# A change to a kernel

A Trainium2 kernel in raw Bass. Each change is traced through the code before it is run; then its result is given, and at the end why.

## The inputs

From the reference program:

~~~python
D_MODEL = 1024
BATCH = 1
SEQ = 512
DEPTH = 2
CHUNK = 64
Q_BLOCK = 128
N_A_LAYERS = DEPTH // 2
N_B_LAYERS = DEPTH - N_A_LAYERS
A_HEADS = 8
A_HEAD_DIM = D_MODEL // (2 * A_HEADS)
B_HEADS = 16
B_HEAD_DIM = D_MODEL // B_HEADS
LEFT_CHUNKS = 8
BAND_CHUNKS = LEFT_CHUNKS + 1
MAX_REL_DIST = 256
D_FF = -(-8 * D_MODEL // (3 * 256)) * 256
ROPE_THETA = 10000.0
LN_EPS = 1e-5
SUBLN_EPS = 1e-5
DEEPNORM_ALPHA = (2 * DEPTH) ** 0.25
DEEPNORM_BETA = (8 * DEPTH) ** -0.25
N_META = 16
EPS = 1e-6
HG_HEADS = 4
HG_DIM = 128
HG_WIDTH = HG_HEADS * HG_DIM
RET_HEADS = 4
RET_DK = 32
RET_DV = 64
RET_QK_WIDTH = RET_HEADS * RET_DK
RET_V_WIDTH = RET_HEADS * RET_DV
ROPE_BASE = 10000.0
LRU_WIDTH = 256
LRU_BLOCKS = 4
LRU_BLOCK = LRU_WIDTH // LRU_BLOCKS
LRU_CONV = 4
LRU_C = 8.0
D_MIX = HG_WIDTH + RET_V_WIDTH + LRU_WIDTH
IN_COLS = sum(IN_SIZES)
IN_SPLITS = tuple(int(s) for s in np.cumsum(IN_SIZES)[:-1])
D_FF_2 = 2816
FFN_CONV = 3
_drawn_inputs = setup_inputs
def setup_inputs(seed=0):
    out = dict(first_inputs(seed))
    for name, value in second_inputs(seed + 1).items():
        if name != "x":
            out[name + "_2"] = value
    return out
def setup_inputs(seed=0):
    import zlib
    import numpy as np
    out = dict(_drawn_inputs(seed))
    spreads = {}
    factors = {'a_subln_g': 4.776,
     'b_rel_bias': 4.545,
     'hg_lb_logits_2': 8.0,
     'hg_norm_g_2': 4.875,
     'ret_norm_g_2': 6.869,
     'lru_gate_a_b_2': 64.0,
     'lru_gate_i_b_2': 33.25,
     'norm_ffn_g_2': 2.955,
     'ffn_conv_b_2': 5.587,
     'final_norm_g_2': 8.014,
     'lru_conv_b_2': 5.985}
    for name, (base, spread) in spreads.items():
        noise = np.random.default_rng([zlib.crc32(name.encode()), seed]).standard_normal(out[name].shape)
        drawn = base * np.exp(spread * noise) if base else spread * noise
        out[name] = __import__('jax').numpy.asarray(drawn.astype(out[name].dtype))
    for name, factor in factors.items():
        out[name] = (out[name] * factor).astype(out[name].dtype)
    return out
~~~

## The kernel

This version passes the check below. Parts that the changes do not touch are left out, as marked.

~~~python
import math
from contextlib import ExitStack
import numpy as np
import concourse.bass as bass
from concourse import mybir
D = 1024
T = 528
META = 16
FF = 2816
NF = FF // 128
ALPHA = 4.0 ** 0.25
RAW = 2
# ... lines 13 to 19 left out
def mixer_column(name):
    base = {"hq": 0, "hf": 512, "v": 1024, "hg": 1536, "rq": 2048, "rk": 2176, "rv": 2304, "rg": 2560, "lx": 2816, "ly": 3072}
# ... lines 22 to 26 left out
    u, at = 3, 0
# ... lines 28 to 91 left out
    at, n = {}, 0
# ... lines 93 to 95 left out
        at[name] = n
        n += k
    return at, n
CI, CM, CG, CB, CPA, CPR, CE = 0, 128, 256, 384, 512, 640, 768
# ... lines 100 to 111 left out
        self.engine, self.n, self.passed = engine, 0, {}
    def wait_ge(self, sem, value):
        if self.passed.get(id(sem), 0) < value:
            self.engine.wait_ge(sem, value)
            self.passed[id(sem)] = value
    def up(self, *event):
        self.n += 1
        if self.counts.counted:
            assert self.counts.value[event] == (self.sem, self.n), event
        else:
            assert event not in self.counts.value, event
            self.counts.value[event] = (self.sem, self.n)
        return self.sem, 1
# ... lines 125 to 145 left out
        self.at = 0
# ... lines 147 to 154 left out
        for _ in range(n):
            self.slot()
    def finish(self):
        for w in self.works:
            for _ in w[0]:
                pass
# ... lines 161 to 166 stand in the diff
    a = 1024 * p + 248
    return [(a, 0, 264), (a + 264, 264, T)]
def rope_slots(g):
    return (15, 23, 31, 39) if g else (30, 32, 34, 39)
def attention_steps(g):
    return 34 if g == 3 else 48
# ... lines 173 to 180 left out
HV = [(META, 264), (264, T)]
def tokens(s):
    first = (META - 2 if s == 6 else META) if s >= 6 else 0
    return [(first, 264), (264, T)]
# ... lines 185 to 191 left out
def in_bank(b, c0, c1):
    return 512 * b + c0 - META, c0, c1
NAT = [(META + 128 * i, META + 128 * i + 128) for i in range(4)]
NAT5 = [(0, META)] + NAT
def build(nc, wts, xT, mT, pp, cst, cstm, tA, tR, causal, biasT, gates, out, spill):
    F = mybir.dt.float32
# ... lines 198 to 206 left out
    with ctx:
# ... lines 208 to 211 left out
        X = sb("X", [128, 8, T])
        XH = sb("XH", [128, 8, T], R)
        XL = sb("XL", [128, 8, T], R)
# ... lines 215 to 218 left out
        C = sb("C", [128, CN])
        rstd = sb("rstd", [128, T])
# ... lines 221 to 223 left out
        TM = sb("tmp", [128, 4, T])
        tmp = [TM[:, i, :] for i in range(4)]
        P = ctx.enter_context(nc.psum_tensor("P", [128, 4096], F))
# ... lines 227 to 247 left out
        SQ = sb("SQ", [128, 6, T], F, ph)
        ph.close()
        GHH = sb("GHH", [128, NF, T], R, ph)
        GHL = sb("GHL", [128, NF, T], R, ph)
        ph.close()
        GH = sb("GH", [128, 8, T], R, ph)
        GL = sb("GL", [128, 8, T], R, ph)
        VI = sb("VI", [128, 5, 512], F, ph)
        VR = sb("VR", [128, 5, 256], F, ph)
        maskw = sb("masks", [128, 216], mybir.dt.int32, ph)
        rmask = sb("rmask", [128, 128], F, ph)
        tab = sb("tab", [128, 4, T], F, ph)
        gw = sb("gw", [128, 4, 128], F, ph)
        hA, hB, hK = (sb(n, [128, T], F, ph) for n in ("hA", "hB", "hK"))
        Qs, Gs, QAs, KBs = ([sb(f"{n}{i}", [128, T], F, ph) for i in range(2)] for n in ("hQ", "hG", "hQA", "hKB"))
        KT = sb("KT", [128, 512], F, ph)
        S = sb("S", [128, 4, 128], F, ph)
        SC = sb("SC", [128, 512], F, ph)
        SD = sb("SD", [128, 144], F, ph)
# ... lines 267 to 270 left out
        masks = maskw[:, :].bitcast(U8).rearrange("p (l c) -> p l c", l=6)
        scd = SC[:, :].rearrange("p (j c) -> p j c", c=128)
        Xf = X[:, :, :].rearrange("p k t -> p (k t)")
        LX = [Xf[:, (T + 3) * n:(T + 3) * (n + 1)] for n in range(2)]
        la, li = (X[:, 3, :], X[:, 5, :]), (X[:, 4, :], tmp[3])
        lth = [LX[n][:, 0:T] for n in range(2)]
# ... lines 277 to 281 left out
        pe_done, act_done, dve_done, pool_done = (semaphore(n + "_done") for n in ("pe", "act", "dve", "pool"))
# ... lines 283 to 291 left out
        at = Counts()
        pe, act, dve, pool, sp = (Line(at, s) for s in (pe_done, act_done, dve_done, pool_done, None))
        ident = C[:, CI:CI + 128]
# ... lines 295 to 302 left out
        C1 = slice(META, T)
# ... lines 304 to 307 left out
        def bank(b, n=512):
            return P[:, 512 * b:512 * b + n]
        def pair_bank(p):
            return P[:, 1024 * p + 248:1024 * p + 248 + T]
# ... lines 312 to 327 left out
        def half(src, sz, c0):
            return src[:, c0:T].rearrange("p (n h s) -> p n h s", h=2, s=sz)
        def sp_program(nc, e):
# ... lines 331 to 353 left out
            for hf, (a, b) in enumerate(HV):
                for m in range(0, 8, 2):
                    sp.wait_ge(*at("final", m + 1, hf))
                    nc.sync.dma_start(out[:, m:m + 2, a - META:b - META], X[:, m:m + 2, a:b]).then_inc(out_stored[m % 4 // 2], 16)
            for i in range(2):
                sp.wait_ge(out_stored[i], 64)
        def pool_program(nc, e):
# ... lines 361 to 370 left out
            nc.gpsimd.dma_start(X[:, :, 0:META], mT).then_inc(meta_loaded, 16)
# ... lines 372 to 382 left out
            for l in range(2):
# ... lines 384 to 400 left out
                pool.wait_ge(*at("ht", l, 0))
                nc.gpsimd.memset(hB[:, :], 1.0).then_inc(*pool.up("hB", l, 1))
                for h in range(2, 4):
                    pool.wait_ge(*at("ht", l, h - 1))
# ... lines 405 to 409 left out
        def pe_program(nc, e):
# ... lines 411 to 419 left out
            def part(u, k, segs, xh, xl, kx, c0, start, stop, loose=False):
                s = u % NS
                for i, (wb, xb) in enumerate(((WL, xh), (WH, xl), (WH, xh))):
                    for a, x0, x1 in segs:
                        ins = nc.tensor.matmul(P[:, a:a + x1 - x0], wb[:, s, 128 * k:128 * k + 128],
                                               xb[:, kx, x0 - c0:x1 - c0], start=start and i == 0, stop=stop and i == 2,
                                               skip_group_check=loose)
# ... lines 427 to 489 left out
            def wide_tokens(u, p, event, slot):
                pe.wait_ge(*at("wlo", u))
                for j, (b, tiles) in enumerate(((2 * p, NAT[0:2]), (2 * (1 - p), [(0, META)]), (2 * p + 1, NAT[2:4]))):
                    take(b)
                    for k in range(8):
                        if k == 4:
                            pe.wait_ge(*at("wlo", u + 1))
                        for n, (c0, c1) in enumerate(tiles):
                            o = P[0:c1 - c0, 512 * b + 256 * n:512 * b + 256 * n + 256]
                            for i, (xb, wb) in enumerate(((XL, WH), (XH, WL), (XH, WH))):
                                ins = nc.tensor.matmul(o, xb[:, k, c0:c1], wb[:, (u + k // 4) % NS, 256 * (k % 4):256 * (k % 4) + 256],
                                                       start=n == 0 and k == 0 and i == 0, stop=k == 7 and i == 2,
                                                       skip_group_check=True)
# ... lines 503 to 509 left out
            def values_of(layer, g, u, slot):
                pe.wait_ge(*at("wlo", u))
                pe.wait_ge(*at("wlo", u + 1))
                for b in range(2):
                    take(b)
                    for k in range(8):
                        for n in range(2):
                            c0, c1 = NAT[2 * b + n]
                            o = P[:, 512 * b + 256 * n:512 * b + 256 * n + 256]
                            for i, (xb, wb) in enumerate(((XL, WH), (XH, WL), (XH, WH))):
                                ins = nc.tensor.matmul(o, xb[:, k, c0:c1], wb[:, (u + k // 4) % NS, 256 * (k % 4):256 * (k % 4) + 256],
                                                       start=n == 0 and k == 0 and i == 0, stop=k == 7 and i == 2,
                                                       skip_group_check=True)
# ... lines 523 to 618 left out
            def layer_norm(s, tiles, us, xh, xl, c0):
# ... lines 620 to 646 left out
                def beside(m, kt):
                    if last == 2:
                        if m == 6 and kt == 3:
                            mean(0)
                        elif m == 7 and kt == 2:
                            var(0, *range(8))
                    elif kt == 3:
                        mean(0)
                    elif kt == 11:
# ... lines 656 to 676 left out
                def between(phase, k):
                    if s == 3:
                        if phase == 0 and k in (1, 2):
                            var(1, 2 * k + 2, 2 * k + 3)
                        elif phase == 1 and k % 4 == 3:
                            sums(1, *range(k - 3, k + 1))
                    elif phase == 0:
                        if k == 2:
                            mean(1)
                        elif k >= 4:
# ... lines 687 to 693 left out
            def out_and_norm(s, u, work, oh, ol, ev):
                more = 0 if s else 2
                out_first(u, work, oh, ol, range(6), [one(n) for n in range(more)] + [one(ln_bank(s, i)) for i in range(3)], (ev,), META, s, more)
                def tiles(i, r):
                    if i < 3:
                        finish_tile(u + more + i, r, oh, ol, (6, 7), (ev,), META)
                    elif i < 3 + more:
                        pe.wait_ge(*at("wlo", u + 2 + i))
                        for k in range(2):
                            ins = part(u + 2 + i, k, r, oh, ol, 6 + k, META, k == 0, k == 1)
                        ins.then_inc(*pe.up("unit", u + 2 + i))
                    else:
                        tile(u + more + i, r, oh, ol, c0=META)
                return layer_norm(s, tiles, ((u + more + 6,), (u + more + 7,)), oh, ol, META)
# ... lines 708 to 718 left out
            def feed_forward(l, between):
# ... lines 720 to 729 left out
                return layer_norm(1 + 2 * l, lambda m, r: down(UD, m, r, HH, HL, "hl", l, META), (range(UD + 21, UD + 24),), HH, HL, META)
# ... lines 731 to 820 left out
                        take(b)
                        half_tile(s, m, hf, us[m - 8 + last], pair_of(m % 3, s)[hf], xh, xl, 0, beside if hf and m == 8 - last else None)
                        give((b,), ("res", s, m, hf))
                def between(phase, k):
                    if phase == 0 and k == 3:
                        sums(1)
                return between if s < 7 else sums(1)
# ... lines 828 to 850 stand in the diff
                    c, o = META + 128 * j, 2048 + 128 * j
                    nc.tensor.matmul(P[0:64, o + 64:o + 128], KBs[0][:, c:c + 64], QAs[0][:, c + 64:c + 128],
                                     start=(j == 0), stop=False, skip_group_check=True)
                for j in range(4):
                    for b in (0, 64):
                        c, o = META + 128 * j + b, 2048 + 128 * j + b
                        ins = nc.tensor.matmul(P[b:b + 32, o + 32:o + 64], KBs[1][:, c:c + 32], QAs[1][:, c + 32:c + 64],
# ... lines 858 to 871 stand in the diff
                take(4)
                v = slice(128 * h, 128 * h + 128)
                nc.tensor.matmul(P[:, 2048:2176], KT[0:16, 384:512], VI[0:16, 0, v], start=True, stop=False, skip_group_check=True)
                for j in range(3):
                    ins = nc.tensor.matmul(P[:, 2176 + 128 * j:2304 + 128 * j], KT[:, 128 * j:128 * j + 128], VI[:, 1 + j, v],
                                           start=False, stop=(j == 2), skip_group_check=True)
                ins.then_inc(*pe.up("hkv", l, h))
# ... lines 879 to 881 left out
                pe.wait_ge(*at("hsc", l, h))
                pe.wait_ge(*at("hd1", l, h, 7))
                take(6, 7)
                o = 1024 * 3 + 248
                nc.tensor.matmul(P[:, o:o + META], VI[0:16, 0, v], SD[0:16, 128:144], start=True, stop=False, skip_group_check=True)
                for j in range(4):
                    c0 = META + 128 * j
# ... lines 889 to 895 stand in the diff
                yield
                pe.wait_ge(*at("hsq", l, h))
                take(4, 5)
                ones_sum(ones_head, tmp[2], two(2), True, True).then_inc(*pe.up("hms", l, h))
                give((4, 5), ("hln", l, h))
                for _ in range(5):
                    yield
# ... lines 903 to 920 left out
            def ret_scores(l):
# ... lines 922 to 928 left out
                for n in range(2):
# ... lines 930 to 935 left out
                    for j in range(4):
                        c = META + 128 * j
                        for hf in range(2):
                            rows = slice(64 * n + 32 * hf, 64 * n + 32 * hf + 32)
                            o = 512 * (6 + hf) + 128 * j
                            ins = nc.tensor.matmul(P[:, o:o + 128], RK[rows, c:c + 128], RQ[rows, c:c + 128],
                                                   start=(j == 0), stop=(j == 3), skip_group_check=True)
# ... lines 943 to 947 left out
                nc.tensor.transpose(P[0:16, 2944:3072], RK[:, 0:16], ident)
                for j in range(3):
                    ins = nc.tensor.transpose(P[:, 2560 + 128 * j:2688 + 128 * j], RK[:, META + 128 * j:META + 128 * j + 128], ident)
# ... lines 951 to 953 left out
            def ret_values(l):
                pe.wait_ge(*at("rkt", l))
                pe.wait_ge(*at("rv", l, 2))
                for i in range(2):
                    take(5)
                    for j in (2 * i, 2 * i + 1):
                        o = 2560 + 256 * (j % 2)
                        k, v = (KTr[:, 128 * j - 128:128 * j], VR[:, j, :]) if j else (KTr[0:16, 384:512], VR[0:16, 0, :])
                        ins = nc.tensor.matmul(P[:, o:o + 256], k, v, start=(j % 2 == 0), stop=(j % 2 == 1), skip_group_check=True)
# ... lines 963 to 966 left out
                for n in range(2):
# ... lines 968 to 971 left out
                    for hf in range(2):
                        hh, s0 = 2 * n + hf, 64 * hf
                        nc.tensor.matmul(P[s0:s0 + 64, o:o + META], VR[:, 0, 64 * hh:64 * hh + 64], SMr[:, hh, :],
                                         start=True, stop=False, skip_group_check=True)
                    for j in range(4):
                        c0 = META + 128 * j
                        for a, b in segments(c0, c0 + 128):
                            for hf in range(2):
                                hh, s0 = 2 * n + hf, 64 * hf
                                nc.tensor.matmul(P[s0:s0 + 64, o + a:o + b], VR[:, 1 + j, 64 * hh:64 * hh + 64],
                                                 SCr[:, hh, a - META:b - META], start=(a == 264), stop=False, skip_group_check=True)
                            for hf in range(2):
                                hh, s0 = 2 * n + hf, 64 * hf
                                rows = slice(32 * hh, 32 * hh + 32)
                                ins = nc.tensor.matmul(P[s0:s0 + 64, o + a:o + b], Sr[rows, j, 64 * hh:64 * hh + 64], RQ[rows, a:b],
                                                       start=False, stop=True, skip_group_check=True)
# ... lines 988 to 1007 left out
            def mixer(l, between):
# ... lines 1009 to 1011 left out
                for n, name in enumerate(("hf", "hq", "hg")):
# ... lines 1013 to 1055 left out
        def act_program(nc, e):
            act.begin(e)
            done = [0]
            def high_half(a):
                nc.scalar.activation(WH[:, 0, a:a + 512], raw[:, 0, a:a + 512], ACT.Copy).then_inc(*act.up(*(("whi", 0) if a else ("whi0",))))
            def highs(upto):
                while done[0] <= min(upto, NU - 1):
# ... lines 1063 to 1068 left out
                    nc.scalar.activation(WH[:, u % NS, 0:length(u)], raw[:, u // 2 % RAW, a:a + length(u)], ACT.Copy
                                         ).then_inc(*act.up("whi", u))
            def pair_a(p):
                for n in range(10):
                    i, lane = n // 2, n % 2
                    b0, ke = 2 + 2 * lane, 128 * (n // 2 + 1)
                    if n < 8:
# ... lines 1076 to 1079 left out
                        elif p:
# ... lines 1081 to 1086 left out
                    if n >= 2:
# ... lines 1088 to 1091 left out
                        nc.scalar.activation(turned(aTs[lane], i),
                                             bank(6, 128 * i + 128).rearrange("p (j c) -> p j c", c=128), ACT.Copy
# ... lines 1094 to 1107 left out
                for lane in range(2):
                    act.wait_ge(*at("anorm", p, lane))
                    nc.scalar.activation(OH[:, 2 * p + lane, :], tmp[lane][:, 0:512], ACT.Copy).then_inc(*act.up("oh", 2 * p + lane))
                    yield
            def layer_a():
# ... lines 1113 to 1116 left out
                def high_part(g, k):
                    for n, at_k in enumerate(rope_slots(g)):
                        if k == at_k + 1:
# ... lines 1120 to 1122 left out
                            nc.scalar.activation(AH[g % 2][:, n, :], rope_buffers(g, n)[0], ACT.Copy).then_inc(*act.up("ah", g, n))
                for g in range(4):
                    work = Weave(48, (pair_a(g - 1), 26)) if g else Weave(48)
                    for n in range(4):
# ... lines 1127 to 1135 left out
                        nc.scalar.activation(rope_buffers(g, n)[0], bank(bank_a(g, n)), ACT.Copy, scale=0.125 if n < 2 else 1.0
# ... lines 1137 to 1141 left out
                    for b in range(2):
# ... lines 1143 to 1146 left out
                        for n in (2 * b, 2 * b + 1):
                            nc.scalar.activation(VN[:, n, vc:vc + 256], v_psum(n), ACT.Copy).then_inc(*act.up("v", 0, g, n))
                    highs(U + 6 * g + 5 + NS)
                    work.finish()
            def layer_norm(s, ver, units, last):
# ... lines 1152 to 1162 left out
                def root(hf):
                    a, b = HV[hf]
                    act.wait_ge(*at("var", s, 7, hf))
                    nc.scalar.activation(rstd[:, a:b], bank(var_bank(hf))[:, a - META:b - META], ACT.Ln, bias=eps5).then_inc(*act.up("ln", s, hf))
# ... lines 1167 to 1177 left out
                if s == 3:
# ... lines 1179 to 1185 left out
                    for m in range(8):
# ... lines 1187 to 1190 left out
                        elif m == 3:
                            highs(top + 3)
                        elif m == 4:
# ... lines 1194 to 1200 left out
                for m in range(8):
# ... lines 1202 to 1204 left out
                    elif m == 3:
                        highs(top + 4 - last)
                    elif m >= 5:
# ... lines 1208 to 1228 left out
            def feed(s, m, hf):
                a, b = tokens(s)[hf]
                act.wait_ge(*at("rnm", s, m, hf))
                nc.scalar.activation(XH[:, m, a:b], tmp[m % 4][:, a:b], ACT.Copy).then_inc(*act.up("xh", s + 1, m, hf))
            def feed_forward(l):
                U = first[f"f{l}"]
                for n in range(2 * NF):
# ... lines 1236 to 1238 left out
                    elif n == 0:
# ... lines 1240 to 1246 left out
                    if n % 2:
                        act.wait_ge(*at("mul", l, m))
                        nc.scalar.activation(HH[:, m, :], tmp[m % 4][:, 0:512], ACT.Copy).then_inc(*act.up("hh", l, m))
# ... lines 1250 to 1257 left out
            def group_b(g):
                for n in range(10):
# ... lines 1260 to 1269 left out
                    for hf in range(2):
                        if n >= 2:
# ... lines 1272 to 1275 left out
                            nc.scalar.activation(turned(aTB[lane][hf], i),
                                                 bank(bank_t(g, hf), 128 * i + 128).rearrange("p (j c) -> p j c", c=128), ACT.Copy
                                                 ).then_inc(*act.up("bT", g, n - 2, hf))
                    yield
                for lane in range(2):
                    act.wait_ge(*at("bpv", g, lane))
                    nc.scalar.activation(OH2[:, 2 * g + lane, :], bank(3 + 2 * lane), ACT.Copy).then_inc(*act.up("oh2", 2 * g + lane))
                    yield
            def layer_b():
# ... lines 1285 to 1287 left out
                for g in range(4):
                    for n in range(4):
# ... lines 1290 to 1296 left out
                        nc.scalar.activation(BH[g % 2][:, n, :], bank(bank_a(g, n)), ACT.Copy, scale=0.125 if n < 2 else 1.0
# ... lines 1298 to 1304 left out
                    for b in range(2):
                        work.slots(8)
                        act.wait_ge(*(at("unit", U + 6 * g + 5) if b else at("vhalf", 1, g)))
                        for n in (2 * b, 2 * b + 1):
                            nc.scalar.activation(VB[:, n, vc:vc + 256], v_psum(n), ACT.Copy).then_inc(*act.up("v", 1, g, n))
# ... lines 1310 to 1318 left out
            def residual(s, units, last):
# ... lines 1320 to 1347 left out
                for m in range(8):
# ... lines 1349 to 1353 left out
                    elif m == 4:
# ... lines 1355 to 1358 left out
            def hgrn(l, h):
                for _ in range(7):
                    yield
                act.wait_ge(*at("hc", l, h, 4))
                if h:
                    act.wait_ge(*at("hpv", l, h - 1))
                else:
                    act.wait_ge(*at("hz1", l))
# ... lines 1367 to 1383 stand in the diff
                if h:
                    act.wait_ge(*at("gl", l, h - 1))
                nc.scalar.activation(tmp[2], pair_bank(3), ACT.Square).then_inc(*act.up("hsq", l, h))
                nc.scalar.activation(QAs[0][:, :], pair_bank(3), ACT.Copy).then_inc(*act.up("ho", l, h))
                yield
                act.wait_ge(*at("hms", l, h))
                nc.scalar.preload_act_table_set("natural_log_exp_and_others")
# ... lines 1391 to 1397 left out
                nc.scalar.activation(GH[:, h, :], tmp[2], ACT.Copy).then_inc(*act.up("gh", l, h))
# ... lines 1399 to 1424 left out
            def lru_gate(l):
                for n in range(2):
                    act.wait_ge(*at("la7", l, n))
                    nc.scalar.activation(GH[:, 6 + n, :], hseq[n], ACT.Copy).then_inc(*act.up("gh", l, 6 + n))
                    yield
                yield
            def ret_scores(l):
# ... lines 1432 to 1434 left out
                nc.scalar.activation(KTr[:, 0:384], P[:, 2560:2944], ACT.Copy).then_inc(*act.up("rkt0", l))
                nc.scalar.activation(KTr[0:16, 384:512], P[0:16, 2944:3072], ACT.Copy).then_inc(*act.up("rkt", l))
                yield
            def ret_values(l):
                yield
                yield
                for n in range(2):
                    act.wait_ge(*at("rpv", l, n))
                    nc.scalar.activation(ro[n], pair_bank(3), ACT.Copy).then_inc(*act.up("ro", l, n))
# ... lines 1444 to 1454 left out
            def ret_gate(l):
                for n in range(2):
                    act.wait_ge(*at("rgm", l, n))
                    nc.scalar.activation(GH[:, 4 + n, :], ro[n], ACT.Copy).then_inc(*act.up("gh", l, 4 + n))
                    yield
                yield
            def mixer(l):
                U = first[f"m{l}"]
                def hf(u, p, h):
                    act.wait_ge(*at("unit", u))
                    if h:
                        act.wait_ge(*at("hp", l, h - 1, -1))
                    nc.scalar.activation(tmp[0], pair_bank(p), ACT.Sigmoid).then_inc(*act.up("hf0", l, h))
                    nc.scalar.activation(tmp[1], pair_bank(p), ACT.Sigmoid, scale=-1.0).then_inc(*act.up("hf", l, h))
# ... lines 1469 to 1475 stand in the diff
                    if h >= 2:
                        act.wait_ge(*at("hn2", l, h - 2))
                    nc.scalar.activation(Gs[h % 2][:, :], pair_bank(p), ACT.Silu).then_inc(*act.up("hg", l, h))
                def lx(u, p, n):
                    act.wait_ge(*at("unit", u))
                    act.wait_ge(spilled, 16 * (l + 1))
                    act.wait_ge(*at("lx0", l, n))
                    nc.scalar.activation(LX[n][:, 3:T + 3], pair_bank(p), ACT.Copy).then_inc(*act.up("lx", l, n))
                def raw_head(name):
                    def evict(u, p, n):
                        act.wait_ge(*at("unit", u))
                        act.wait_ge(*at("la5", l, 1))
                        nc.scalar.activation(rraw[n], pair_bank(p), ACT.Copy).then_inc(*act.up(name, l, n))
# ... lines 1489 to 1493 left out
                def ly(u, p, n):
                    act.wait_ge(*at("unit", u))
                    act.wait_ge(*at("hp", l, 3, -1))
                    nc.scalar.activation(tmp[n], pair_bank(p), ACT.Gelu_apprx_tanh).then_inc(*act.up("ly", l, n))
                def wide(name, u, p, slots):
                    dst, c = {"v0": (VI, 0), "v1": (VI, 256), "rv": (VR, 0)}[name]
                    for j, (b, n) in enumerate(((2 * p, 1), (2 * (1 - p), 0), (2 * p + 1, 3))):
                        works.slots(4 if j == 1 else 8)
                        act.wait_ge(*(at("unit", u + 1) if j == 2 else at(name, l, "part", j)))
                        if j == 1:
                            act.wait_ge(*at("vr0", l))
                            nc.scalar.activation(dst[0:META, 0, c:c + 256], P[0:META, 512 * b:512 * b + 256], ACT.Copy
                                                 ).then_inc(*act.up(name, l, j))
                        else:
                            nc.scalar.activation(dst[:, n:n + 2, c:c + 256], bank(b).rearrange("p (n c) -> p n c", c=256), ACT.Copy
                                                 ).then_inc(*act.up(name, l, j))
                evicts = {"hf": hf, "hq": hq, "hg": hg, "lx": lx, "rq": raw_head("rq"), "rk": raw_head("rk"), "rg": rg, "ly": ly}
                for n, evict in enumerate((hf, hq, hg)):
# ... lines 1512 to 1527 left out
            def conv_glu(l):
                U = first[f"g{l}"]
                a0, a1 = tokens(4 + 2 * l)[0][0], tokens(5 + 2 * l)[0][0]
                for n in range(2 * NF):
# ... lines 1532 to 1546 left out
                    else:
                        act.wait_ge(*at("gmul", l, m))
                        nc.scalar.activation(GHH[:, m, a1:], tmp[2 * m % 4][:, a1:], ACT.Copy).then_inc(*act.up("ghh", l, m))
# ... lines 1550 to 1558 left out
            for k in range(8):
                act.wait_ge(x_loaded[k], 16)
                nc.scalar.activation(XH[:, k, C1], X[:, k, C1], ACT.Copy).then_inc(*act.up("xh", 0, k))
# ... lines 1562 to 1579 left out
        def dve_program(nc, e):
# ... lines 1581 to 1641 left out
            def layer_a():
# ... lines 1643 to 1656 left out
                for g in range(4):
                    work = Weave(48, (pair_a(g - 1), 26)) if g else Weave(48)
                    for k in range(0 if g else 24, 48):
# ... lines 1660 to 1662 left out
                        for n, at_k in enumerate(rope_slots(g)):
                            if k == at_k:
                                rotate(g, n)
                            elif k == at_k + 3:
# ... lines 1667 to 1669 left out
            def layer_norm(s, ver, tiles, last):
                order = tile_order(s)
                for i, us in enumerate(tiles[:8 - last]):
# ... lines 1673 to 1683 left out
                    elif s in (0, 2):
# ... lines 1685 to 1702 left out
                def res(m, hf):
                    a, b = HV[hf]
                    x, pb = X[:, m, a:b], bank(HALF_BANK[m, hf])[:, a - META:b - META]
# ... lines 1706 to 1715 left out
                def centre(hf, *ms):
                    a, b = HV[hf]
                    pb = bank(mean_bank(s, hf))[:, a - META:b - META]
# ... lines 1719 to 1764 left out
                for m in range(10):
# ... lines 1766 to 1773 left out
                    elif 5 <= m < 9:
# ... lines 1775 to 1864 left out
            def group_b(g):
                def biased(n):
# ... lines 1867 to 1869 left out
                    both = X[:, k:k + 2, META:META + ke]
                    dve.wait_ge(*at("bs", g, n))
                    for hf in range(2):
# ... lines 1873 to 1876 left out
                        elif g:
# ... lines 1878 to 1907 left out
            def layer_b():
# ... lines 1909 to 1918 left out
                for g in range(4):
                    work = Threads((group_b(g), 33, 3, attention_steps(g)))
                    for k in range(attention_steps(g)):
# ... lines 1922 to 1924 left out
                        elif k == 4:
                            lows(U + 6 * g + 3 + NS)
                        elif g == 3 and k == 18:
                            lows(U + 23 + NS)
                        elif g < 3 and k > 16:
                            if k % 8 == 1 and k > 17:
                                low_part(g + 1, k // 8 - 3)
                            elif k % 8 == 2:
# ... lines 1933 to 1943 left out
            def output_tail(U, work):
                for k in range(30):
# ... lines 1946 to 1948 left out
                    elif k in (8, 14):
# ... lines 1950 to 1984 left out
            def hgrn(l, h):
                lbv = lbvs[l]
                Q, K, A, B = Qs[h % 2], hK, hA, hB
                def prep(lev):
                    b, sz, c0 = lev % 2, 1 << lev, 0 if lev < 4 else META
                    qa, kb = QAs[b], KBs[b]
                    Av, Bv, Qv, Kv, QAv, KBv = (half(x, sz, c0) for x in (A, B, Q, K, qa, kb))
                    if lev == 0:
                        dve.wait_ge(*at("hq", l, h))
                        dve.wait_ge(*at("hB", l, h))
                        dve.wait_ge(*at("hp", l, h, -1))
                        if h:
                            dve.wait_ge(*at("hn1", l, h - 1))
                    if lev >= 2:
                        dve.wait_ge(*at("hs", l, h, lev - 2))
                    if lev:
                        dve.wait_ge(*at("hA", l, h, lev - 1))
                    if lev < 2 and h == 0:
                        nc.vector.tensor_tensor(qa[:, :], Q[:, :], A[:, :], ALU.mult).then_inc(*dve.up("hd1" if lev else "hp", l, h, lev))
                    else:
                        nc.vector.tensor_tensor(QAv[:, :, 1, :], Qv[:, :, 1, :], Av[:, :, 1, :], ALU.mult
                                                ).then_inc(*dve.up("hd1" if lev else "hp", l, h, lev))
                    if h == 0 and 0 < lev < 3:
                        nc.vector.tensor_tensor(kb[:, :], K[:, :], B[:, :], ALU.mult).then_inc(*dve.up("hp", l, h, lev))
                    elif lev:
                        nc.vector.tensor_tensor(KBv[:, :, 0, :], Kv[:, :, 0, :], Bv[:, :, 0, :], ALU.mult).then_inc(*dve.up("hp", l, h, lev))
                    nb = (T - c0) // (2 * sz)
                    ea = Av[:, :, 1, sz - 1:sz].broadcast_to([128, nb, sz])
                    dve.wait_ge(*at("hp", l, h, lev))
                    nc.vector.tensor_tensor(Bv[:, :, 0, :], Bv[:, :, 0, :], ea, ALU.mult).then_inc(*dve.up("hBl", l, h, lev))
                    eb = Av[:, :, 0, sz - 1:sz].broadcast_to([128, nb, sz])
                    dve.wait_ge(*at("hBl", l, h, lev))
# ... lines 2017 to 2023 stand in the diff
                    dve.wait_ge(*at("hst", l, h - 1, 3))
                nc.vector.tensor_scalar(A[:, :], tmp[0], lbv[:, 4 + h:5 + h], lbv[:, h:h + 1], ALU.mult, ALU.add
                                        ).then_inc(*dve.up("hz", l, h))
                nc.vector.tensor_scalar(K[:, :], tmp[1], lbv[:, 4 + h:5 + h], float(128 ** -0.5), ALU.mult, ALU.mult
                                        ).then_inc(*dve.up("hp", l, h, -1))
# ... lines 2029 to 2038 stand in the diff
                            dve.wait_ge(mask_loaded, 16 * (l + 1))
# ... lines 2040 to 2055 stand in the diff
                if h:
                    dve.wait_ge(*at("hpv", l, h - 1))
                nc.vector.tensor_scalar(S[:, 0, :], bank(4, 128), 1.0, None, ALU.mult).then_inc(*dve.up("hst", l, h, 0))
                for j in range(1, 4):
                    dve.wait_ge(*at("hst", l, h, j - 1))
                    nc.vector.scalar_tensor_tensor(S[:, j, :], S[:, j - 1, :], A[:, META + 128 * j - 1:META + 128 * j],
                                                   P[:, 2048 + 128 * j:2176 + 128 * j], ALU.mult, ALU.add
# ... lines 2063 to 2068 left out
                nc.vector.scalar_tensor_tensor(tmp[2], QAs[0][:, :], par("hgn", l), tmp[2], ALU.mult, ALU.mult
# ... lines 2070 to 2078 left out
            def lru(l):
                def conv(n):
# ... lines 2081 to 2085 left out
                    nc.vector.tensor_scalar(y, x[:, 3:T + 3], cw(3), par("lcb", 2 * l + n), ALU.mult, ALU.add).then_inc(*dve.up("lc", l, n, 0))
                    for j in range(3):
                        dve.wait_ge(*at("lc", l, n, j))
                        nc.vector.scalar_tensor_tensor(y, x[:, j:j + T], cw(j), y, ALU.mult, ALU.add
# ... lines 2090 to 2215 left out
            def conv_glu(l):
                U = first[f"g{l}"]
                a0, a1 = tokens(4 + 2 * l)[0][0], tokens(5 + 2 * l)[0][0]
                for n in range(2 * NF):
# ... lines 2220 to 2228 left out
                    nc.vector.scalar_tensor_tensor(y[:, a0 + 1:T], p[:, a0:T - 1], w(1), y[:, a0 + 1:T], ALU.mult, ALU.add).then_inc(*dve.up("conv1", l, n))
                    dve.wait_ge(*at("conv1", l, n))
                    nc.vector.scalar_tensor_tensor(y[:, a0 + 2:T], p[:, a0:T - 2], w(0), y[:, a0 + 2:T], ALU.mult, ALU.add).then_inc(*dve.up("conv", l, n))
# ... lines 2232 to 2270 left out
        at.counted = True
# ... lines 2272 to 2287 left out
def constants():
# ... lines 2289 to 2303 left out
    for lev in range(-1, 5):
        b = 1 << max(lev, 0)
        on = s == t if lev < 0 else (s < t) & (s // (2 * b) == t // (2 * b)) & (s // b != t // b)
        blk = on[0:32, 0:32]
        m[:, lev + 1, 0:128] = np.tile(blk, (4, 4))
        if lev < 4:
            m[0:16, lev + 1, 128:144] = blk[0:16, 0:16]
    inv = (f(10000.0) ** (-np.arange(0, 64, 2, dtype=f) / f(64))).astype(f)
    ang = np.arange(512, dtype=f)[:, None] * inv[None, :]
    co, si = np.cos(ang).T, np.sin(ang).T
    ta = np.stack([np.concatenate([co] * 4), np.concatenate([-si, si, -si, si])], 1).astype(f)
    th = (f(10000.0) ** (-np.linspace(0.0, 1.0, 16, dtype=f))).astype(f)
    ang = np.arange(T, dtype=f)[:, None] * th[None, :]
    co, si = np.cos(ang).T, np.sin(ang).T
    h = np.arange(4, dtype=np.float64)
    lg = np.repeat(np.log1p(-np.exp2(-5.0 - h)), 32)[:, None] * np.arange(T)
# ... lines 2320 to 2332 left out
def pack_params(p):
    at, n = param_columns()
# ... lines 2335 to 2337 left out
    def tiles(a):
        return a.reshape(-1, 128).T
# ... lines 2340 to 2348 left out
    put("retn", np.concatenate([p["ret_norm_g_2"]] * 2, 1).T)
# ... lines 2350 to 2357 left out
def kernel(**inputs):
# ... lines 2359 to 2366 left out
    c, masks, ta, tr, causal = constants()
# ... lines 2368 to 2392 left out
~~~

## The check

Each version is built for the chip and then run in the instruction-level simulator with its race detector on. The run must end, and the outputs must be finite and agree with the reference within bounds. A version can fail by a data race, a semaphore race, a deadlock, NaN or inf, wrong values, a read of memory that it has not written, or a refusal by the build. The simulator fills memory that was never written with NaN and refuses most reads of bytes that still belong to an earlier tile.

## Change 1, to the kernel above

~~~diff
--- before.py
+++ after.py
@@ -161,6 +161,8 @@
 def mixer_threads(hgrn, lru, ret_scores, ret_values, lru_gate, ret_gate):
     return Threads((lru(), 10, 30, 94), (hgrn(0), 16, 1, 57), (hgrn(1), 16, 54, 102), (hgrn(2), 16, 98, 146), (hgrn(3), 16, 145, 193),
                    (ret_scores(), 6, 112, 142), (ret_values(), 8, 157, 185), (ret_gate(), 3, 182, 197), (lru_gate(), 3, 188, 206))
+def level_area(lev):
+    return 2192 if lev == 0 else 2048
 def one(b):
     return [(512 * b, META, T)]
 def two(p):
@@ -828,23 +830,26 @@
             def hgrn(l, h):
                 Q = Qs[h % 2]
                 yield
-                for lev in range(-1, 5):
-                    b = lev % 2
-                    qa, kb = (Q, hK) if lev < 0 else (QAs[b], hK if lev == 0 else KBs[b])
-                    pe.wait_ge(*at("hp", l, h, lev))
-                    pe.wait_ge(*at("hq", l, h))
+                for levels in ((-1, 0), (1,), (2,), (3,), (4,)):
                     take(4)
-                    for j in range(4):
-                        for r in range(0, 128, 32):
-                            c, o = META + 128 * j + r, 2048 + 32 * j
-                            ins = nc.tensor.matmul(P[r:r + 32, o:o + 32], kb[:, c:c + 32], qa[:, c:c + 32],
-                                                   start=(j == 0), stop=(j == 3), skip_group_check=True)
-                    if lev < 4:
-                        ins = nc.tensor.matmul(P[0:16, 2176:2192], kb[:, 0:16], qa[:, 0:16], start=False, stop=True,
-                                               skip_group_check=True)
-                    ins.then_inc(*pe.up("hs", l, h, lev))
+                    for lev in levels:
+                        qa, kb = (Q, hK) if lev < 0 else (QAs[lev % 2], hK if lev == 0 else KBs[lev % 2])
+                        area = level_area(lev)
+                        pe.wait_ge(*at("hp", l, h, lev))
+                        pe.wait_ge(*at("hq", l, h))
+                        for j in range(4):
+                            for r in range(0, 128, 32):
+                                c, o = META + 128 * j + r, area + 32 * j
+                                ins = nc.tensor.matmul(P[r:r + 32, o:o + 32], kb[:, c:c + 32], qa[:, c:c + 32],
+                                                       start=(j == 0 and lev != 0), stop=(j == 3), skip_group_check=True)
+                        if lev < 4:
+                            ins = nc.tensor.matmul(P[0:16, area + 128:area + 144], kb[:, 0:16], qa[:, 0:16], start=False, stop=True,
+                                                   skip_group_check=True)
+                        ins.then_inc(*pe.up("hs", l, h, lev))
                     give((4,), ("hc", l, h, lev))
                     yield
+                    if lev == 0:
+                        yield
                 pe.wait_ge(*at("hp", l, h, 6))
                 take(4)
                 for j in range(4):
@@ -858,14 +863,14 @@
                                                start=(j == 0 and b == 64), stop=(j == 3), skip_group_check=True)
                 ins.then_inc(*pe.up("hs", l, h, 6))
                 give((4,), ("hsc", l, h))
-                yield
                 pe.wait_ge(*at("hp", l, h, 7))
                 take(5)
-                nc.tensor.transpose(P[0:16, 2944:3072], KBs[1][:, 0:16], ident)
+                nc.tensor.transpose(P[0:16, 2944:3072], hK[:, 0:16], ident)
                 for j in range(3):
-                    ins = nc.tensor.transpose(P[:, 2560 + 128 * j:2688 + 128 * j], KBs[1][:, META + 128 * j:META + 128 * j + 128], ident)
+                    ins = nc.tensor.transpose(P[:, 2560 + 128 * j:2688 + 128 * j], hK[:, META + 128 * j:META + 128 * j + 128], ident)
                 ins.then_inc(*pe.up("ht", l, h))
                 give((5,), ("hkt", l, h))
+                yield
                 yield
                 pe.wait_ge(*at("hkt", l, h))
                 pe.wait_ge(*at(f"v{h // 2}", l, 2))
@@ -889,7 +894,7 @@
                     for a, b in segments(c0, c0 + 128):
                         nc.tensor.matmul(P[:, o + a:o + b], VI[:, 1 + j, v], SC[:, a - META:b - META],
                                          start=(a == 264), stop=False, skip_group_check=True)
-                        ins = nc.tensor.matmul(P[:, o + a:o + b], S[:, j, :], QAs[1][:, a:b], start=False, stop=True,
+                        ins = nc.tensor.matmul(P[:, o + a:o + b], S[:, j, :], Q[:, a:b], start=False, stop=True,
                                                skip_group_check=True)
                 ins.then_inc(*pe.up("hpv", l, h))
                 give((6, 7), ("ho", l, h))
@@ -1367,17 +1372,17 @@
                 for r in range(0, 128, 32):
                     nc.scalar.activation(scd[r:r + 32, :, r:r + 32], SD[r:r + 32, 0:128].rearrange("p (j c) -> p j c", c=32), ACT.Copy
                                          ).then_inc(*act.up("hsd", l, h, r))
+                act.wait_ge(*at("ht", l, h))
+                if h:
+                    act.wait_ge(*at("hkv", l, h - 1))
+                nc.scalar.activation(KT[:, 0:384], P[:, 2560:2944], ACT.Copy).then_inc(*act.up("hkt0", l, h))
+                nc.scalar.activation(KT[0:16, 384:512], P[0:16, 2944:3072], ACT.Copy).then_inc(*act.up("hkt", l, h))
                 act.wait_ge(*at("hs", l, h, 6))
                 pb = bank(4).rearrange("p (j c) -> p j c", c=128)
                 for i, (r0, r1, c) in enumerate(((0, 32, 32), (64, 96, 96), (0, 64, 64))):
                     nc.scalar.activation(scd[r0:r1, :, c:c + r1 - r0], pb[r0:r1, :, c:c + r1 - r0], ACT.Copy
                                          ).then_inc(*act.up(*(("hsc", l, h) if i == 2 else ("hs6", l, h, i))))
                 yield
-                act.wait_ge(*at("ht", l, h))
-                if h:
-                    act.wait_ge(*at("hkv", l, h - 1))
-                nc.scalar.activation(KT[:, 0:384], P[:, 2560:2944], ACT.Copy).then_inc(*act.up("hkt0", l, h))
-                nc.scalar.activation(KT[0:16, 384:512], P[0:16, 2944:3072], ACT.Copy).then_inc(*act.up("hkt", l, h))
                 yield
                 yield
                 act.wait_ge(*at("hpv", l, h))
@@ -1469,7 +1474,7 @@
                 def hq(u, p, h):
                     act.wait_ge(*at("unit", u))
                     if h >= 2:
-                        act.wait_ge(*at("hp", l, h - 2, 7))
+                        act.wait_ge(*at("hpv", l, h - 2))
                     nc.scalar.activation(Qs[h % 2][:, :], pair_bank(p), ACT.Silu).then_inc(*act.up("hq", l, h))
                 def hg(u, p, h):
                     act.wait_ge(*at("unit", u))
@@ -2017,7 +2022,8 @@
                     nc.vector.tensor_tensor(Av[:, :, 1, :], Av[:, :, 1, :], eb, ALU.mult).then_inc(*dve.up("hA", l, h, lev))
                 def merge(lev):
                     n = 144 if lev < 4 else 128
-                    nc.vector.copy_predicated(SD[:, 0:n], masks[:, lev + 1, 0:n], P[:, 2048:2048 + n]).then_inc(*dve.up("hc", l, h, lev))
+                    a = level_area(lev)
+                    nc.vector.copy_predicated(SD[:, 0:n], masks[:, lev + 1, 0:n], P[:, a:a + n]).then_inc(*dve.up("hc", l, h, lev))
                 dve.wait_ge(*at("hf", l, h))
                 dve.wait_ge(*at("lb", l))
                 if h:
@@ -2029,10 +2035,14 @@
                 dve.wait_ge(*at("hz", l, h))
                 prep(0)
                 yield
-                for lev in range(-1, 5):
-                    dve.wait_ge(*at("hs", l, h, lev))
-                    if lev == -1:
-                        if h:
+                prep(1)
+                yield
+                for levels in ((-1, 0), (1,), (2,), (3,), (4,)):
+                    for lev in levels:
+                        dve.wait_ge(*at("hs", l, h, lev))
+                        if lev >= 0:
+                            dve.wait_ge(*at("hc", l, h, lev - 1))
+                        elif h:
                             dve.wait_ge(*at("hpv", l, h - 1))
                             dve.wait_ge(*at("hsd", l, h - 1, 96))
                         else:
@@ -2040,16 +2050,15 @@
                             nc.vector.memset(SC[:, :], 0.0).then_inc(*dve.up("hz1", l))
                             nc.vector.memset(SD[:, :], 0.0).then_inc(*dve.up("hz2", l))
                             dve.wait_ge(*at("hz2", l))
-                    else:
-                        dve.wait_ge(*at("hc", l, h, lev - 1))
-                    merge(lev)
+                        merge(lev)
                     prep(lev + 2)
-                    yield
-                dve.wait_ge(*at("hs", l, h, 6))
+                    if lev < 4:
+                        yield
                 dve.wait_ge(*at("hA", l, h, 6))
-                nc.vector.tensor_tensor(KBs[1][:, 0:META + 384], K[:, 0:META + 384], B[:, 0:META + 384], ALU.mult
+                nc.vector.tensor_tensor(K[:, 0:META + 384], K[:, 0:META + 384], B[:, 0:META + 384], ALU.mult
                                         ).then_inc(*dve.up("hp", l, h, 7))
-                nc.vector.tensor_tensor(QAs[1][:, META:T], Q[:, META:T], A[:, META:T], ALU.mult).then_inc(*dve.up("hd1", l, h, 7))
+                nc.vector.tensor_tensor(Q[:, META:T], Q[:, META:T], A[:, META:T], ALU.mult).then_inc(*dve.up("hd1", l, h, 7))
+                yield
                 yield
                 yield
                 dve.wait_ge(*at("hkv", l, h))
~~~

### Trace

1. Hunks in order.
- H1: new `level_area`: 2192 for level 0, else 2048.
- H2 (PE): levels -1 and 0 share one `take(4)`; level 0 writes at 2192 with no `start`; `give` once per group; extra `yield` after level 0.
- H3 (PE): `yield` moved from before the transposes to after; transposes read `hK` instead of `KBs[1]`; bank 5.
- H4 (PE): the state matmul reads `Q` instead of `QAs[1]`.
- H5 (ACT): `KT` copies (`hkt0`, `hkt`) moved ahead of the `hs 6` wait.
- H6 (ACT): `hq` waits `hpv h-2` instead of `hp h-2, 7`.
- H7 (DVE): `merge` reads `P[:, a:a+n]`, `a = level_area(lev)`.
- H8 (DVE): `prep(1)` hoisted before the loop; merges grouped; one `prep` per group.
- H9 (DVE): wait on `hs 6` removed; final products written in place into `K` and `Q`; yields shifted.

2. H1/H2, geometry. Bank 4 is columns 2048..2559. Level -1 writes 2048..2175 (j=0..3) and the meta block 2176..2191 on partitions 0..15. Level 0 writes 2192..2319 and its meta block 2320..2335. The two areas are disjoint and both lie inside bank 4.

3. H2, accumulation bits. Level -1, j=0 has `start=True` for r=0,32,64,96, so all four quadrants of bank 4 are cleared. The Trainium skill, "PSUM — Partial Sum Buffer", states that a later matmul without the first flag overwrites where the bit is clear, and that groups sharing a bank this way need disjoint columns. Level -1 sets bits only in 2048..2191. Level 0, in 2192..2335, finds clear bits and overwrites. Levels 1..4 have `j == 0 and lev != 0` true and clear again. The values are right.

4. H2/H8, the group (-1, 0) on both engines, h=0.
PE: `take(4)`, waits `hp -1` and `hq`, 17 matmuls, increment `hs -1`. It then waits `hp 0` and `hq`, issues 17 matmuls into bank 4 at 2192.., and increments `hs 0`.
DVE: `prep(0)` and `prep(1)` come first, so `hp 0` is already raised before the loop. For lev=-1: `dve.wait_ge(*at("hs", l, h, lev))`, the h=0 branch (two memsets, wait `hz2`), then `merge(-1)` reads `P[:, 2048:2192]` on all 128 partitions. For lev=0: wait `hs 0`, wait `hc -1`, `merge(0)`.

5. Question: what keeps `merge(-1)` apart from the level-0 matmuls? In the old code each level did `take(4)` and `give((4,), ("hc", l, h, lev))`, so level 0 could start only after `hc -1`. Now `give` sits outside `for lev in levels` and runs with lev=0 only. Between `hs -1` and the level-0 matmuls PE waits only on `hp 0` and `hq`. Neither follows `merge(-1)`: `hp 0` is incremented earlier in the DVE stream, so its count is met before `hc -1`. In the other direction, `merge(-1)` waits `hs -1` only. The extra waits for h>0 (`hpv h-1`, `hsd h-1`) concern earlier PE and ACT work and do not reach `hs 0`. So a DVE read of bank 4, all quadrants, and PE writes to bank 4, all quadrants, are unordered. The bytes differ, but the same page states that two engines on one bank and quadrant collide even at disjoint columns, and that the guard has to be by bank and quadrant. This is a PSUM bank conflict at the first head, h=0, and it repeats for every h and l.

6. H8, event inventory. The prep calls are 0, 1, then `prep(lev + 2)` with lev=0,1,2,3,4, giving 2..6. Every level 0..6 is still prepared once. `hc -1`..`hc 4` are all raised. `prep(2)` waits `hs 0`, which was already waited before `merge(0)`. `prep(1)` writes `QAs[1]`/`KBs[1]` earlier than before. For h>0, `prep(0)` waits `hn1 h-1`; the lines raising `hn1` are left out. The last PE reader of `QAs[1]` for head h-1 is now `hs 6` of h-1, and DVE has waited `hkv h-1`, a later PE event, earlier in its own stream. That closes the overwrite.

7. H9, in-place write of `K` (`hK`). PE readers of `hK`: levels -1 and 0, both finished, since DVE waited `hs 0` and later. DVE readers: `prep(6)` reads `Kv` with increment `hp 6`, followed by `dve.wait_ge(*at("hp", l, h, lev))` inside the same prep. The write comes after `hA 6`. `Q` is read by PE only at level -1, and on DVE last by `prep(6)` before the write, under `hd1 6`, which precedes `hp 6` on the same counter. The removed `hs 6` wait guarded `KBs[1]`/`QAs[1]`, which these two instructions no longer write.

8. H3, transposes. They wait `hp 7`, the in-place `K` product, and read columns 0..15 and 16..399, matching `0:META + 384`. The operand stays fp32 in SBUF. The next head rewrites `hK` at `hp h+1, -1`, after `hst h, 3`, which follows the wait on `hkv h`, a PE event after `ht h`. The reads are complete before the rewrite.

9. H4/H6, `Q` lifetime. The state matmul reads `Q[:, a:b]` with a ≥ 16 after `pe.wait_ge(*at("hd1", l, h, 7))`, matching the write `Q[:, META:T]`. The last reader is now `hpv h`, and `hq` for h+2 waits `hpv h`, which is the needed edge. Whether this later wait can stall depends on where `hq h+2` sits against `hpv h` in the woven streams; `Threads` and the unit order are left out.

10. H5, ACT order. ACT waits `ht h`, copies bank 5 to `KT`, then waits `hs 6`. On PE, `hs 6` precedes `ht`, and `ht` needs `hp 7` from DVE and `take(5)`, neither of which needs `hsc h`. `KT` is overwritten only after `hkv h-1`. `hkv` waits `hkt`, and `take(4)` there waits `hsc`, which ACT raises just after. No cycle appears in the printed lines.

11. Yield counts. PE: one yield fewer from the merged group, one added after level 0, one moved; total unchanged. DVE: old loop 6 yields; new has 1 after `prep(1)`, 4 in the loop and 1 added after the final products, again 6. ACT keeps the same yields. The 16 steps per thread still hold, though positions shift by a step.

12. Weighing. Values, events and buffer lifetimes close in steps 2, 3 and 6 to 11. The one open fault is step 5: `merge(-1)` reads bank 4 while the level-0 matmuls write the same bank and quadrants, with no semaphore either way. The missing order is structural and holds on every schedule, met at l=0, h=0. A stall from H6 rests on unseen lines and would come at a later head, so it ranks below. The forecast is a data race by PSUM bank conflict.

Verdict before the run: it fails with a data race (chance of passing: 17 in 100).

### Result

The version failed with a data race.

~~~text
PsumBankConflict: PSUM bank conflict (core 0): DVE READ(P) and the earlier PE WRITE(P) both use PSUM bank 4, partitions 0-31, and nothing orders them: the earlier instruction is PE instruction #6657 and engine DVE is only synchronized with PE instructions through #6640.
Prior Instruction I-15154 :  PE Matmult out=[dt.float32@P_set+2320:[[4096, 16], [1, 16]]] in=[dt.float32@hQA0_set:[[528, 128], [1, 16]], dt.float32@hK_set:[[528, 128], [1, 16]]] start_tensor_calc=False stop_tensor_calc=True tile_size=(128, 32) tile_position=(0, 0)  update:S[pe_done]++1
Current Instruction I-5842 : DVE CopyPredicated wait:S[dve_done]>=1130 out=[dt.float32@SD_set:[[144, 128], [1, 144]]] in=[dt.uint8@masks_set:[[864, 128], [1, 144]], dt.float32@P_set+2048:[[4096, 128], [1, 144]]]  update:S[dve_done]++1
~~~

## Trying a fix

Step 5 found this. PE #6657, the meta matmul at 2320, is the 17th after #6640, the `hs -1` instruction; the DVE read at 2048 is `merge(-1)`. It needs `hs 0` first, which preserves the shared `take(4)` and `give`; bank 5 keeps its guard.

~~~diff
--- before.py
+++ after.py
@@ -2040,5 +2040,5 @@
                 for levels in ((-1, 0), (1,), (2,), (3,), (4,)):
                     for lev in levels:
-                        dve.wait_ge(*at("hs", l, h, lev))
+                        dve.wait_ge(*at("hs", l, h, levels[-1]))
                         if lev >= 0:
                             dve.wait_ge(*at("hc", l, h, lev - 1))
~~~

Both level areas are complete before `merge(-1)` reads bank 4, and level 1 waits for `hc 0`, so PE and DVE never overlap there. The wait adds no cycle: `hs 0` needs only `hp 0` and `hq`, and `prep(0)` raises `hp 0` before the loop. Event counts stay the same. The remaining risk is a hidden fault: the later `hq` wait on `hpv`, or shifted slots, might deadlock through left-out lines. Chance of passing: 84 in 100.

The patched version passed the check.

The run confirms that `merge(-1)` is now ordered behind level 0; the patched version was not run on a chip. The patch cures the fault and gives up the overlap of `merge(-1)` with level 0's matmuls. By the printed code, a PE wait for `hc -1` before level 0 would also order the two, but only in place of this patch: with both, each engine would wait for the other. It was not run. The forecast's "`hs 0` needs only `hp 0` and `hq`" is false: PE passes `take(4)` and waits for `hp -1` first. The words on bank 5, and those on level 1's wait for `hc 0`, rest on the left-out `take` and `give`.

## Why change 1 failed

The rule that decides comes from the message and the Trainium skill, "PSUM — Partial Sum Buffer": two engines on one bank and quadrant need an order even at disjoint columns. Before the change, each level had its own `take(4)` and `give((4,), ("hc", l, h, lev))`, which held level 0 behind `hc -1`. By that page a chip is harmed when the accesses overlap in time: status 1004 and mostly wrong reads (not run on a chip).

The trace in hindsight. Step 5 decided it, with the real cause. Four phrases are false. Step 5, "`merge(-1)` waits `hs -1` only": at h=0 it also waits `mask_loaded` and `hz2`; neither reaches `hs 0`. Step 7, "`Q` is read by PE only at level -1": the state matmul also reads `Q[:, a:b]`, after `hd1 7`. Step 7, "PE readers of `hK`: levels -1 and 0": the transposes also read `hK`, after `hp 7`. Step 7, "DVE readers: `prep(6)` reads `Kv`": `prep(1)` to `prep(5)` read it too, earlier in the same stream and before `hp 6`. Steps 5 and 10 rested on the left-out bodies of `take` and `give`; step 9 on the left-out `Threads`, as did step 11 for the shifted slots. The stall doubted in step 9 did not occur in the simulator: the patched version keeps the `hpv h-2` wait. The message's `dve_done` wait likely marks h=0; "repeats for every h and l" was not shown by a run.

To carry over. When two matmul groups are packed into one PSUM bank under a single take and give, check that the reader of the first group, if it is on another engine, is ordered against the second group's writes: either it waits for the last write of the whole pack, or the second group waits for that read. Disjoint columns do not separate two engines on the same bank and quadrant.
